# A change to a kernel

A Trainium2 kernel in Tile for eight cores. Each change is traced through the code before it is run; then its result is given, and at the end why.

## The inputs

From the reference program:

~~~python
D_MODEL = 1024
BATCH = 1
SEQ = 512
DEPTH = 1
EPS = 1e-5
GLA_HEADS = 4
GLA_DK = 128
GLA_DV = 256
GLA_RANK = 16
GLA_TAU = 16.0
GLA_CHUNK = 64
GLA_QK_DIM = GLA_HEADS * GLA_DK
GLA_V_DIM = GLA_HEADS * GLA_DV
SSD_DINNER = 2 * D_MODEL
SSD_HEADDIM = 64
SSD_HEADS = SSD_DINNER // SSD_HEADDIM
SSD_GROUPS = 4
SSD_HPG = SSD_HEADS // SSD_GROUPS
SSD_STATE = 128
SSD_CONV = 4
SSD_CONV_PAD = (1, 2)
SSD_CHUNK = 64
SSD_BC_DIM = SSD_GROUPS * SSD_STATE
SSD_CONV_DIM = SSD_DINNER + 2 * SSD_BC_DIM
N_EXPERTS = 32
TOP_K = 4
D_FF = D_MODEL
SWIGLU_LIMIT = 7.0
SWIGLU_ALPHA = 1.702
MOE_BLOCK = 128
IN_WIDTHS = (GLA_QK_DIM, GLA_QK_DIM, GLA_V_DIM, GLA_V_DIM, GLA_RANK, GLA_RANK,
             SSD_DINNER, SSD_CONV_DIM, 2 * SSD_HEADS, D_MODEL, D_MODEL)
D_IN_PROJ = sum(IN_WIDTHS)
kernel_name = 'hybrid_gla_ssd_moe_block'
_drawn_inputs = setup_float32
def setup_float32(seed: int = 0) -> dict:
    key = jax.random.key(0)
    ks = iter(jax.random.split(key, 32))
    nrm = lambda shape, scale: jax.random.normal(next(ks), shape, jnp.float32) * scale
    gain = lambda shape: 1.0 + nrm(shape, 0.02)
    L = DEPTH
    u = jax.random.uniform(next(ks), (2, L, SSD_HEADS), jnp.float32)
    dt0 = jnp.exp(u * (math.log(0.1) - math.log(0.001)) + math.log(0.001))
    dt_bias = dt0 + jnp.log(-jnp.expm1(-dt0))
    a_log = jnp.log(jax.random.uniform(next(ks), (2, L, SSD_HEADS), jnp.float32, 1.0, 16.0))
    return {
        'x': nrm((BATCH, SEQ, D_MODEL), 1.0),
        'norm_mix_g': gain((L, D_MODEL)),
        'w_in': nrm((L, D_MODEL, D_IN_PROJ), D_MODEL ** -0.5),
        'gla_fw2_f': nrm((L, GLA_RANK, GLA_QK_DIM), GLA_RANK ** -0.5),
        'gla_fb_f': nrm((L, GLA_QK_DIM), 0.1),
        'gla_fw2_b': nrm((L, GLA_RANK, GLA_QK_DIM), GLA_RANK ** -0.5),
        'gla_fb_b': nrm((L, GLA_QK_DIM), 0.1),
        'gla_norm_g': gain((L, GLA_DV)),
        'conv_w': nrm((L, SSD_CONV, SSD_CONV_DIM), SSD_CONV ** -0.5),
        'conv_b': nrm((L, SSD_CONV_DIM), 0.02),
        'dt_bias_f': dt_bias[0],
        'dt_bias_b': dt_bias[1],
        'a_log_f': a_log[0],
        'a_log_b': a_log[1],
        'ssd_d': 1.0 + nrm((L, SSD_HEADS), 0.1),
        'ssd_norm_g': gain((L, SSD_DINNER)),
        'w_up_gla': nrm((L, GLA_V_DIM, D_MODEL), GLA_V_DIM ** -0.5),
        'w_up_ssd': nrm((L, SSD_DINNER, D_MODEL), SSD_DINNER ** -0.5),
        'w_out': nrm((L, D_MODEL, D_MODEL), D_MODEL ** -0.5),
        'norm_ffn_g': gain((L, D_MODEL)),
        'w_router': nrm((L, D_MODEL, N_EXPERTS), D_MODEL ** -0.5),
        'b_router': nrm((L, N_EXPERTS), 0.01),
        'w1': nrm((L, N_EXPERTS, D_MODEL, 2 * D_FF), D_MODEL ** -0.5),
        'b1': nrm((L, N_EXPERTS, 2 * D_FF), 0.01),
        'w2': nrm((L, N_EXPERTS, D_FF, D_MODEL), D_FF ** -0.5),
        'b2': nrm((L, N_EXPERTS, D_MODEL), 0.01),
        'norm_final_g': gain((D_MODEL,)),
    }
def setup_float32(seed=0):
    import zlib
    import numpy as np
    out = dict(_drawn_inputs(seed))
    spreads = {}
    factors = {'gla_norm_g': 2.956, 'b1': 8.0, 'b2': 8.0, 'norm_final_g': 2.845}
    for name, (base, spread) in spreads.items():
        noise = np.random.default_rng([zlib.crc32(name.encode()), seed]).standard_normal(out[name].shape)
        drawn = base * np.exp(spread * noise) if base else spread * noise
        out[name] = jnp.asarray(drawn.astype(out[name].dtype))
    for name, factor in factors.items():
        out[name] = (out[name] * factor).astype(out[name].dtype)
    return out
def setup_inputs():
    return {k: jnp.asarray(v).astype(jnp.bfloat16) for k, v in setup_float32(0).items()}
~~~

## The kernel

This version passes the check below. Parts that the changes do not touch are left out, as marked.

~~~python
import numpy as np
import ml_dtypes
import concourse.bass as bass
from concourse import mybir
ACT = mybir.ActivationFunctionType
ALU = mybir.AluOpType
BF = mybir.dt.bfloat16
F32 = mybir.dt.float32
HF = mybir.dt.float16
EPS = 1e-5
EXT = 16384
CAP = 128
GROUPS = [list(range(8))]
C8 = ("core_a", "core_b", "hbm")
C4 = ("core_a", "core_b")
def input_shard_spec():
    return {
        "gla_fw2_f": (None, None, C4),
        "gla_fw2_b": (None, None, C4),
        "gla_fb_f": (None, C4),
        "gla_fb_b": (None, C4),
        "dt_bias_f": (None, C8),
# ... lines 23 to 62 left out
def kernel(tc, ins, outs):
# ... lines 64 to 75 left out
    with st:
# ... lines 77 to 80 left out
        def pst(shape=(128, 512), dt=F32):
            return ps.tile(list(shape), dt, tag="ps", name="ps")
        def after(later, earlier):
            tc.add_manual_dep(later.ins, earlier.ins.name, mybir.DependencyInfo(mybir.DependencyClass.NoSync, mybir.DependencyReason.DATA), reason="issue order")
        class Reg:
            def __init__(self, base, size):
                self.cur, self.end = base, base + size
            def tile(self, shape, dt, name, **kw):
                n = int(np.prod(shape[1:])) * (4 if dt == F32 else 2)
                o = self.cur
                self.cur = o + (n + 31) // 32 * 32
                assert self.cur <= self.end, (name, self.cur, self.end)
                return ov.tile(shape, dt, name=name, offset=o)
            def ring(self, shape, dt, name, bufs):
                return [self.tile(shape, dt, name + str(i)) for i in range(bufs)]
        SL = 16384
        def slot(i, n=1):
            return Reg(i * SL, n * SL)
        def chunk_src(e, nm):
            if nm == "c":
                w = ins["w2"][0, e].rearrange("(j k p) c -> j p k c", p=128, j=2)
                return [w[j] for j in range(2)]
            m = "ab".index(nm)
            w = ins["w1"][0, e].rearrange("(k p) (j m c) -> j m p k c", p=128, j=2, m=2)
            return [w[j, m] for j in range(2)]
        def chunk_dst(t, nm, j):
            return t[:, j * 4 : j * 4 + 4, :] if nm == "c" else t[:, :, j * 512 : (j + 1) * 512]
        order = [(0, "a"), (0, "b"), (1, "a"), (0, "c"), (1, "b"), (2, "a"), (1, "c"), (2, "b"), (3, "a"), (2, "c"), (3, "b"), (3, "c")]
        wt = {}
        def load_chunk(i, sl, gate=None):
            e, nm = order[i]
            t = slot(sl).tile([128, 8, 1024], BF, name="wc%d" % i)
            if gate is not None:
                g.tensor_copy(out=t[0:1, 0:8:4, 0:1000:600][:, :, 0:1] if nm == "c" else t[0:1, 0:1, 0:1024:512].rearrange("p k c -> p c k"), in_=gate)
            for j, src in enumerate(chunk_src(e, nm)):
                nc.sync.dma_start(out=chunk_dst(t, nm, j), in_=src)
            wt[e, nm] = t
        cb = cp.tile([128, 2048], BF, name="cb")
        cf = cp.tile([128, 168], F32, name="cf")
        identh = cp.tile([128, 128], HF, name="identh")
        nhalf = cp.tile([128, 4], F32, name="nhalf")
        g.memset(nhalf[:], -0.5)
        ncap = cp.tile([128, 1], F32, name="ncap")
        g.memset(ncap[:], -float(CAP))
        epsc = cp.tile([128, 1], F32, name="epsc")
        g.memset(epsc[:], EPS)
        rA = slot(2)
        x_sb = rA.tile([128, 4, 1024], BF, name="x_sb")
        xn = rA.tile([128, 4, 1024], HF, name="xn")
# ... lines 130 to 137 left out
        w_ld = rW.tile([128, 8, 40], BF, name="w_ld")
# ... lines 139 to 141 left out
        colb = cp.tile([128, 80], BF, name="colb")
        cols = cp.tile([128, 80], F32, name="cols")
        g.memset(colb[:], 0.0)
        cpos = [0]
        def col(src, n=1, parts=slice(0, 128), at=None):
            o = cpos[0] if at is None else at
            if at is None:
                cpos[0] += n
            g.dma_start(out=colb[parts, o : o + n], in_=src)
            return cols[:, o : o + n]
        p1 = lambda a: a.rearrange("(p o) -> p o", o=1)
        gmix = col(ins["norm_mix_g"][0].rearrange("(k p) -> p k", p=128), 8)
        i_g8 = v.tensor_copy(out=cols[:, 0:8], in_=colb[:, 0:8])
        def rsq(dst, src, n, eps, parts=128):
            v.tensor_scalar(out=dst, in0=src, scalar1=n, scalar2=eps, op0=ALU.mult, op1=ALU.add)
            w = dst.shape[-1]
            g.tensor_tensor(out=dst, in0=dst, in1=nhalf[0:parts, 0:w], op=ALU.pow)
        ss = ap.tile([128, 4], F32, name="ss")
        rstd = ap.tile([128, 4], F32, name="rstd")
        xnT = rX.tile([128, 8, 512], HF, name="xnT")
        junk = rW.tile([128, 1024], BF, name="junk")
        junk2 = rW.tile([128, 1024], BF, name="junk2")
# ... lines 164 to 181 left out
        o_ = cpos[0]
# ... lines 183 to 190 left out
        fw2 = cp.tile([32, 2, 128], BF, name="fw2")
# ... lines 192 to 196 left out
        ident = cb[:, 0:128]
# ... lines 198 to 203 left out
        def load_w(name, off, n):
            t = rW.tile([128, 8, n], BF, name=name)
            nc.sync.dma_start(out=t[:], in_=win[0, :, bass.ds(off, n)].rearrange("(kt p) c -> p kt c", p=128))
            return t
# ... lines 208 to 217 left out
        after(v.tensor_copy(out=cols[:, 8:12], in_=colb[:, 8:12]), i_xt)
# ... lines 219 to 225 left out
        cbx = cp.tile([1, 256], BF, name="cbx")
# ... lines 227 to 234 left out
        gfn = col(ins["norm_ffn_g"][0].rearrange("(k p) -> p k", p=128), 8)
        c3 = cpos[0]
        wr_b = cp.tile([128, 8, 32], BF, name="wr_b")
        g.dma_start(out=wr_b[:], in_=ins["w_router"][0].rearrange("(k p) c -> p k c", p=128))
        br_bc = cp.tile([64, 32], BF, name="br_bc")
        g.dma_start(out=br_bc[:], in_=ins["b_router"][0:1, :].partition_broadcast(64))
        x_own = cp.tile([64, 1024], BF, name="x_own")
        for q in range(4):
            g.dma_start(out=x_own[q * 16 : (q + 1) * 16, :], in_=ins["x"][0, bass.ds(pid * 16 + q * 128, 16), :])
        b2_sb = cp.tile([32, 1024], BF, name="b2_sb")
# ... lines 245 to 248 left out
        def projT(w, c0=0, n=128):
            p_ = pst()
            for k in range(8):
                pe.matmul(p_[0:n, :], lhsT=w[:, k, c0 : c0 + n], rhs=xnT[:, k, :], start=(k == 0), stop=(k == 7))
            return p_
        with tc.manual_schedule(engines={mybir.EngineType.PE}):
            p_ld = projT(w_ld, 0, 40)
            lrT = ap.tile([32, 512], HF, name="lrT")
            v.tensor_copy(out=lrT[:], in_=p_ld[0:32, :])
            R8 = slice(32, 40)
            ea = ap.tile([128, 1], F32, name="ea")
            s.activation(out=ea[R8, :], in_=dts[R8, 1:2], func=ACT.Exp)
            rw = rS.tile([128, 7, 512], F32, name="rw")
            LA, A_, B_, T1, T2, T3, DT = range(7)
            PC, T4 = T1, T2
            tinyc = ap.tile([128, 1], F32, name="tinyc")
            g.memset(tinyc[:], 1e-18)
            onec = ap.tile([128, 1], F32, name="onec")
            v.memset(onec[:], 1.0)
            def R(k):
                return rw[R8, k, :]
# ... lines 270 to 280 left out
            PA = ap.tile([128, 512], BF, name="PA")
            PB = ap.tile([128, 512], BF, name="PB")
# ... lines 283 to 293 left out
            rf = ap.tile([128, 12], F32, name="rf")
# ... lines 295 to 300 left out
            bd = ap.tile([128, 8, 4], F32, name="bd")
# ... lines 302 to 305 left out
            def silu2(dst, p_):
                th = th_r[thc[0] % 2]
                thc[0] += 1
                w = p_.shape[-1]
                acts.append(s.activation(out=th[:, 0:w], in_=p_, func=ACT.Tanh, scale=0.5))
                v.scalar_tensor_tensor(out=dst, in0=th[:, 0:w], scalar=1.0, in1=p_, op0=ALU.add, op1=ALU.mult)
            q_ps = projT(w_q)
            qT = ap.tile([128, 512], HF, name="qT")
            s.activation(out=qT[:], in_=q_ps[:], func=ACT.Copy, scale=128.0 ** -0.5)
            k_ps = projT(w_k)
            kT = ap.tile([128, 512], HF, name="kT")
            v.tensor_copy(out=kT[:], in_=k_ps[:])
            gw = rX.tile([128, 4, 512], F32, name="gw")
            bc_ = ap.tile([128, 2, 2, 8], F32, name="bc_")
# ... lines 320 to 339 left out
            xp = ap.tile([128, 4, 516], HF, name="xp")
            dg = ap.tile([128, 4, 4, 128], BF, name="dg")
# ... lines 342 to 356 left out
            v_sb = ap.tile([128, 4, 128], HF, name="v_sb")
            v.tensor_copy(out=v_sb[:].rearrange("p t c -> p (t c)"), in_=v_ps[:])
            pl = cp.tile([128, 4, 512], HF, name="pl")
# ... lines 360 to 365 left out
            onesf = ap.tile([128, 128], F32, name="onesf")
            v.memset(onesf[:], 1.0)
            pe.matmul(p_r[:, 0:32], lhsT=onesf[R8, :], rhs=bd[R8].rearrange("p r i -> p (r i)"), start=True, stop=True)
            arefB = ap.tile([128, 8, 4], F32, name="arefB")
# ... lines 370 to 375 left out
            alT = ap.tile([128, 4, 8], F32, name="alT")
            beT = ap.tile([128, 4, 4, 8], F32, name="beT")
# ... lines 378 to 389 left out
            zs = ap.tile([128, 4, 256], HF, name="zs")
# ... lines 391 to 397 left out
            w_us = slot(3, 2).tile([128, 16, 1024], BF, name="w_us")
            w_ug = slot(5).tile([128, 8, 1024], BF, name="w_ug")
            w_o = slot(6).tile([128, 8, 1024], BF, name="w_o")
# ... lines 401 to 407 left out
            BC = ap.tile([128, 2, 512], HF, name="BC")
            xb_ = ap.tile([128, 512], F32, name="xb_")
# ... lines 410 to 415 left out
            xs2 = ap.tile([128, 4, 256], HF, name="xs2")
# ... lines 417 to 440 left out
            CBs = ap.tile([128, 4, 512], HF, name="CBs")
# ... lines 442 to 448 left out
            ld = ap.tile([128, 2, 512], F32, name="ld")
            rG = Reg(ap.cur, 10752)
            qd = ap.tile([128, 2, 512], BF, name="qd")
            kd = ap.tile([128, 2, 512], BF, name="kd")
            qo = ap.tile([128, 2, 3, 128], HF, name="qo")
            ko = ap.tile([128, 2, 768], HF, name="ko")
            kofs = {}
            for d in range(2):
                L = cum[d]
# ... lines 458 to 465 left out
                for n in range(3):
                    I = n + 1 if d == 0 else n
                    bl = slice(I * 128, (I + 1) * 128)
                    s.activation(out=qo[:, d, n, :], in_=L[:, bl], func=ACT.Exp, scale=sq, bias=bc_[:, d, pq, 4 + n : 5 + n])
                    lo, hi = (0, 128 * I) if d == 0 else (128 * (I + 1), 512)
                    i_es = s.activation(out=ko[:, d, off : off + hi - lo], in_=L[:, lo:hi], func=ACT.Exp, scale=-sq, bias=bc_[:, d, 1 - pq, 4 + n : 5 + n])
                    v.tensor_tensor(out=ko[:, d, off : off + hi - lo], in0=kT[:, lo:hi], in1=ko[:, d, off : off + hi - lo], op=ALU.mult)
                    kofs[d, I] = off - lo
                    off += hi - lo
                q0 = 128 if d == 0 else 0
                v.tensor_tensor(out=qo[:, d].rearrange("p n i -> p (n i)"), in0=qT[:, q0 : q0 + 384], in1=qo[:, d].rearrange("p n i -> p (n i)"), op=ALU.mult)
            h4 = lambda a: a.rearrange("p j (h c) -> p j h c", h=4)
            xbt = ap.tile([128, 2, 6, 256], BF, name="xbt")
            xofs = {}
            for d in range(2):
                off = 0
                for n in range(3):
                    I = n + 1 if d == 0 else n
                    lo, hi = (0, I) if d == 0 else (I + 1, 4)
                    for J in range(lo, hi):
                        (v if (J + n) % 2 == 0 else g).tensor_tensor(
                            out=xbt[:, d, off + J - lo, :].rearrange("p (h c) -> p h c", h=4),
                            in0=xs2[:, J, :].rearrange("p (h c) -> p h c", h=4),
                            in1=beT[:, I, J, d * 4 : d * 4 + 4].unsqueeze(2).to_broadcast([128, 4, 64]),
                            op=ALU.mult,
                        )
                    xofs[d, I] = off - lo
                    off += hi - lo
            Dx = ap.tile([128, 4, 4, 64], BF, name="Dx")
            dbf = ap.tile([128, 4], F32, name="dbf")
            after(v.tensor_scalar(out=dbf[:], in0=dbc[:], scalar1=0.5, scalar2=None, op0=ALU.mult), i_dt)
            for t in range(4):
                g.tensor_tensor(out=Dx[:, t], in0=xs2[:, t, :].rearrange("p (h c) -> p h c", h=4), in1=dbf[:].unsqueeze(2).to_broadcast([128, 4, 64]), op=ALU.mult)
            Wd = rC.tile([128, 4, 512], BF, name="Wd")
            for h in range(4):
                for I in range(4):
                    v.tensor_tensor(out=Wd[:, h, I * 128 : I * 128 + 128], in0=es_r[2 * h][:, I * 128 : I * 128 + 128], in1=CBs[:, I, I * 128 : I * 128 + 128], op=ALU.mult)
            ya_r = ap.ring([128, 2, 4, 64], F32, "ya", 2)
            y1_r = rC.ring([128, 256], F32, "y1", 2)
            y2h = rC.tile([128, 4, 256], HF, name="y2h")
            for I in range(4):
                yd = pst((128, 256))
                for h in range(4):
                    pe.matmul(yd[:, h * 64 : (h + 1) * 64], lhsT=Wd[:, h, I * 128 : (I + 1) * 128], rhs=xs2[:, I, h * 64 : (h + 1) * 64], start=(h == 0), stop=False)
                yo = pst()
                ds_ = [d for d in range(2) if (I > 0 if d == 0 else I < 3)]
                for d in ds_:
                    lo, hi = (0, I) if d == 0 else (I + 1, 4)
                    for J in range(lo, hi):
                        pe.matmul(yo[:, d * 256 : (d + 1) * 256], lhsT=CBs[:, J, I * 128 : (I + 1) * 128], rhs=xbt[:, d, xofs[d, I] + J, :], start=(J == lo), stop=(J == hi - 1))
                ya, y1 = ya_r[I % 2], y1_r[I % 2]
                pe.matmul(yd[:], lhsT=ident, rhs=Dx[:, I].rearrange("p h c -> p (h c)"), start=False, stop=True)
                d0, d1 = ds_[0], ds_[-1] + 1
                v.tensor_tensor(
                    out=ya[:, d0:d1],
                    in0=yo[:, d0 * 256 : d1 * 256].rearrange("p (d h c) -> p d h c", d=d1 - d0, h=4),
                    in1=alT[:, I, d0 * 4 : d1 * 4].rearrange("p (d h) -> p d h", h=4).unsqueeze(3).to_broadcast([128, d1 - d0, 4, 64]),
                    op=ALU.mult,
                )
# ... lines 525 to 529 left out
            xoT = cp.tile([128, 512], BF, name="xoT")
            p_ = pst((128, 512), BF)
            for k in range(8):
                pe.transpose(p_[:, k * 64 : (k + 1) * 64], x_own[:, k * 128 : (k + 1) * 128], ident[0:64, 0:64])
            v.tensor_copy(out=xoT[:], in_=p_[:])
            b1r = cp.tile([64, 128], BF, name="b1r")
            g.dma_start(out=b1r[:], in_=ins["b1"][0].rearrange("e (f p) -> (e f) p", p=128))
            b1c = cp.tile([128, 4, 16], F32, name="b1c")
            p_ = pst((128, 512), BF)
            pe.transpose(p_[:, 0:64], b1r[:], ident[0:64, 0:64])
            v.tensor_copy(out=b1c[:].rearrange("p e f -> p (e f)"), in_=p_[:, 0:64])
            v.tensor_scalar(out=b1c[:, :, 8:16], in0=b1c[:, :, 8:16], scalar1=1.0, scalar2=None, op0=ALU.add)
            wr = cp.tile([128, 8, 32], F32, name="wr")
            after(v.tensor_tensor(out=wr[:], in0=wr_b[:], in1=gfn.unsqueeze(2).to_broadcast([128, 8, 32]), op=ALU.mult), i_dt)
            yT = cp.tile([128, 2, 512], HF, name="yT")
            for c in range(2):
                p_ = pst((128, 512), HF)
                for I in range(4):
                    pe.transpose(p_[:, I * 128 : (I + 1) * 128], y2h[:, I, c * 128 : (c + 1) * 128], identh[:])
                if c == 0:
                    s.copy(out=yT[:, c, :], in_=p_[:])
                else:
                    v.tensor_copy(out=yT[:, c, :], in_=p_[:])
            yx = cp.tile([128, 8, 2, 64], HF, name="yx")
# ... lines 554 to 558 left out
            S_sb = ap.tile([128, 4, 512], HF, name="S_sb")
            df = [pst(), pst()]
            for d in range(2):
                for I in range(4):
                    bl = slice(I * 128, (I + 1) * 128)
                    pe.matmul(df[d][:, bl], lhsT=kd[:, d, bl], rhs=qd[:, d, bl], start=True, stop=True)
            dm = ap.tile([128, 2, 512], HF, name="dm")
            for d, m in ((0, maskf), (1, maskb)):
                v.tensor_tensor(out=r4(dm[:, d]), in0=r4(df[d][:]), in1=m.unsqueeze(1).to_broadcast([128, 4, 128]), op=ALU.mult)
            for J in range(4):
                p_ = pst()
                for I in range(4):
                    bl = slice(I * 128, (I + 1) * 128)
                    if I == J:
                        continue
                    d = 0 if I > J else 1
                    n = I - 1 if d == 0 else I
                    o = kofs[d, I] + J * 128
                    pe.matmul(p_[:, bl], lhsT=ko[:, d, o : o + 128], rhs=qo[:, d, n, :], start=True, stop=True)
                if J > 0:
                    s.copy(out=S_sb[:, J, 0 : J * 128], in_=p_[:, 0 : J * 128])
                if J < 3:
                    v.tensor_copy(out=S_sb[:, J, (J + 1) * 128 :], in_=p_[:, (J + 1) * 128 :])
                bl = slice(J * 128, (J + 1) * 128)
                v.tensor_tensor(out=S_sb[:, J, bl], in0=dm[:, 0, bl], in1=dm[:, 1, bl], op=ALU.add)
            o_ps = pst()
            for J in range(4):
                pe.matmul(o_ps[:], lhsT=v_sb[:, J, :], rhs=S_sb[:, J, :], start=(J == 0), stop=(J == 3))
            s.copy(out=pl[:, 3, :], in_=o_ps[:])
            plx = cp.tile([128, 8, 4, 64], HF, name="plx")
            with tc.collective(replica_groups=GROUPS, shared_outs=[plx[:]], sems=1) as cc:
                inc = 0
                for c in range(4):
                    inc += cc.remote_dma_broadcast_einops(plx[:, :, c, :], pl[:, c, :], remote_sem=cc.sems[0], rearrange="R P (q S p) -> S P R (q p)", sizes=dict(q=4, p=16))
                cc.wait_inc(cc.sems[0], inc, acquire=[plx[:]])
        bp = Reg(8 * SL, 3 * SL + EXT)
        bq = Reg(10 * SL, SL + EXT)
        def norm_rst(sq, n, scale, name):
            p_ = pst()
            for i in range(n):
                pe.matmul(p_[:, 0:256], lhsT=ones, rhs=sq[:, :, i, :], start=(i == 0), stop=(i == n - 1))
            r_ = rG.tile([128, 256], F32, name=name)
            i_ = s.activation(out=r_[:], in_=p_[:, 0:256], func=ACT.Ln, scale=scale, bias=epsc[:, 0:1])
            after(i_, i_pl)
            s.activation(out=r_[:], in_=r_[:], func=ACT.Exp, scale=-0.5)
            return r_
        i_pl = s.preload_act_table_set("natural_log_exp_and_others")
        for a_ in acts + [i_es, i_tn]:
            after(i_pl, a_)
        sqy = bq.tile([128, 1024], BF, name="sqy")
        s.activation(out=sqy[:], in_=yx[:].rearrange("p r c t -> p (r c t)"), func=ACT.Square)
        rsy = norm_rst(sqy[:].rearrange("p (g h t) -> p g h t", g=4, h=4), 4, 0.25 / 512, "rsy")
        yg = bq.tile([128, 16, 64], F32, name="yg")
        yg16 = bq.tile([128, 16, 64], HF, name="yg16")
        v.tensor_tensor(out=yg[:], in0=yx[:].rearrange("p r c t -> p (r c) t"), in1=sng.unsqueeze(2).to_broadcast([128, 16, 64]), op=ALU.mult)
        v.tensor_tensor(out=yg16[:].rearrange("p (g h) t -> p g h t", h=4), in0=yg[:].rearrange("p (g h) t -> p g h t", h=4), in1=rsy[:].rearrange("p (g t) -> p g t", g=4).unsqueeze(2).to_broadcast([128, 4, 4, 64]), op=ALU.mult)
        load_chunk(3, 7, gate=yx[0:1, 0, 0:2, 0:1])
        pp = pst()
# ... lines 617 to 619 left out
        sqo = rG.tile([128, 512], BF, name="sqo")
# ... lines 621 to 624 left out
        og = rG.tile([128, 8, 64], F32, name="og")
        og16 = rG.tile([128, 8, 64], HF, name="og16")
        v.tensor_tensor(out=og[:], in0=o_in, in1=plx[:, :, 2, :], op=ALU.mult)
        v.tensor_tensor(out=og[:].rearrange("p (g h) t -> p g h t", h=2), in0=og[:].rearrange("p (g h) t -> p g h t", h=2), in1=gng.unsqueeze(1).unsqueeze(3).to_broadcast([128, 4, 2, 64]), op=ALU.mult)
        v.tensor_tensor(out=og16[:].rearrange("p (g h) t -> p g h t", h=2), in0=og[:].rearrange("p (g h) t -> p g h t", h=2), in1=rso[:].rearrange("p (g t) -> p g t", g=4).unsqueeze(2).to_broadcast([128, 4, 2, 64]), op=ALU.mult)
        pg = pst()
        for m in range(8):
            for k in range(8):
                pe.matmul(pg[:, m * 64 : (m + 1) * 64], lhsT=w_ug[:, k, m * 128 : (m + 1) * 128], rhs=og16[:, k, :], start=(k == 0), stop=(k == 7))
        m1 = rG.tile([128, 8, 64], F32, name="m1")
        v.scalar_tensor_tensor(out=m1[:], in0=plx[:, :, 0, :], scalar=1.0, in1=g8(pg[:]), op0=ALU.add, op1=ALU.mult)
        m2 = bq.tile([128, 8, 64], F32, name="m2")
        mx = bp.tile([128, 8, 64], HF, name="mx")
# ... lines 638 to 641 left out
        gfin_bc = bp.tile([64, 1024], BF, name="gfin_bc")
# ... lines 643 to 647 left out
        hT = bq.tile([128, 8, 64], F32, name="hT")
        hTf = hT[:].rearrange("p k t -> p (k t)")
        v.scalar_tensor_tensor(out=hTf, in0=p_h[:], scalar=0.5, in1=xoT[:], op0=ALU.mult, op1=ALU.add)
        sqh = bq.tile([128, 8, 64], BF, name="sqh")
# ... lines 652 to 660 left out
        hs = bp.tile([64, 8], F32, name="hs")
        s.activation(out=hs[:, 0:1], in_=p_l[0:64, 32:33], func=ACT.Ln, scale=1.0 / 1024, bias=epsc[0:64, 0:1])
        s.activation(out=hs[:, 1:2], in_=hs[:, 0:1], func=ACT.Exp, scale=-0.5)
        pay = bp.tile([64, 1024], HF, name="pay")
        s.activation(out=pay[:, 0:512], in_=p_t[0][0:64, :], func=ACT.Copy, scale=hs[:, 1:2])
        v.tensor_scalar(out=pay[:, 512:1024], in0=p_t[1][0:64, :], scalar1=hs[:, 1:2], scalar2=None, op0=ALU.mult)
        lg = bq.tile([64, 32], F32, name="lg")
        v.scalar_tensor_tensor(out=lg[:], in0=p_l[0:64, 0:32], scalar=hs[:, 1:2], in1=br_bc[:], op0=ALU.mult, op1=ALU.add)
        m8 = bp.tile([64, 8], F32, name="m8")
        v.max(out=m8[:], in_=lg[:])
        nmx = bp.tile([64, 1], F32, name="nmx")
        v.tensor_scalar(out=nmx[:], in0=m8[:, 0:1], scalar1=-1.0, scalar2=None, op0=ALU.mult)
        el = bq.tile([64, 32], F32, name="el")
        s.activation(out=el[:], in_=lg[:], func=ACT.Exp, bias=nmx[:, 0:1])
        v.scalar_tensor_tensor(out=el[:], in0=lg[:], scalar=m8[:, 3:4], in1=el[:], op0=ALU.is_ge, op1=ALU.mult, accum_out=hs[:, 2:3])
        v.reciprocal(out=hs[:, 3:4], in_=hs[:, 2:3])
        payg = bp.tile([64, 32], HF, name="payg")
        v.tensor_scalar(out=payg[:], in0=el[:], scalar1=hs[:, 3:4], scalar2=None, op0=ALU.mult)
        rE = Reg(bp.cur, 8192)
        ev = bp.tile([128, 4, 1024], HF, name="ev")
        eg = bp.tile([128, 4, 32], HF, name="eg")
        with tc.collective(replica_groups=GROUPS, shared_outs=[ev[:], eg[:]], sems=2) as cc:
            inc = cc.remote_dma_broadcast_einops(ev[:], pay[:], remote_sem=cc.sems[0], repeat="R (q p) f -> S (R p) q f", sizes=dict(q=4))
            inc2 = cc.remote_dma_broadcast_einops(eg[:], payg[:], remote_sem=cc.sems[1], repeat="R (q p) f -> S (R p) q f", sizes=dict(q=4))
            cc.wait_inc(cc.sems[1], inc2, acquire=[eg[:]])
            cc.wait_inc(cc.sems[0], inc, acquire=[ev[:]])
        h = bp.tile([64, 1024], F32, name="h")
        s.copy(out=h[:, 0:512], in_=p_t[0][0:64, :])
        v.tensor_copy(out=h[:, 512:1024], in_=p_t[1][0:64, :])
        p_ = pst((128, 512), HF)
        pe.transpose(p_[0:32, 0:64], payg[:], identh[0:64, 0:64])
        gT = bp.tile([32, 64], HF, name="gT")
        s.copy(out=gT[:], in_=p_[0:32, 0:64])
        Gl = bp.tile([128, 4, 4], HF, name="Gl")
        v.tensor_copy(out=Gl[:], in_=eg[:, :, bass.ds(pidv * 4, 4)])
        M = bp.tile([128, 4, 4], HF, name="M")
# ... lines 697 to 700 left out
        Mf = M[:].rearrange("p q e -> p (q e)")
        pe.matmul(p_p[:, 0:16], lhsT=upper, rhs=Mf, start=True, stop=False)
        for q in range(3):
            pe.matmul(p_p[:, (q + 1) * 4 : 16], lhsT=ones, rhs=M[:, q : q + 1, :].to_broadcast([128, 3 - q, 4]), start=False, stop=(q == 2))
        pm = bp.tile([128, 16], F32, name="pm")
        v.scalar_tensor_tensor(out=pm[:], in0=p_p[:, 0:16], scalar=1.0, in1=Mf, op0=ALU.add, op1=ALU.mult)
        P = bp.tile([128, 4, 4, 128], HF, name="P")
        xg = bp.tile([128, 8, 512], BF, name="xg")
        gs = bp.tile([128, 4], F32, name="gs")
        PT = bp.tile([128, 4, 512], HF, name="PT")
        act_r = bp.ring([128, 8, 128], HF, "act", 2)
        gt_r = bp.ring([128, 512], F32, "gt", 2)
        ln_r = bp.ring([128, 512], HF, "ln", 2)
        tht_r = bp.ring([128, 512], HF, "tht", 2)
        Yg = bp.tile([128, 4, 1024], HF, name="Yg")
        for m in range(2):
            g.memset(gt_r[m][:], 0.0)
            g.memset(ln_r[m][:], 0.0)
        p_n = pst()
        for q in range(4):
            pe.matmul(p_n[:, 0:4], lhsT=ones, rhs=M[:, q, :], start=(q == 0), stop=(q == 3))
        cnt4 = bp.tile([128, 4], mybir.dt.int32, name="cnt4")
        v.tensor_scalar(out=cnt4[:], in0=p_n[:, 0:4], scalar1=1.0, scalar2=float(CAP), op0=ALU.max, op1=ALU.min)
        def build_P(e):
            for q in range(4):
                v.tensor_scalar(out=P[:, q, e, :], in0=iota1, scalar1=pm[:, q * 4 + e : q * 4 + e + 1], scalar2=None, op0=ALU.is_equal)
        regs = {}
        def load_lengths(eng, e):
            n = eng.value_load(cnt4[0:1, e : e + 1], min_val=1, max_val=CAP)
            r = eng.shape_register(e)
            regs[eng, e] = (r, eng.move_shape([r], [[(1, n)]]))
        def gather(e):
            p_x = [pst(), pst()]
            for k in range(8):
                for q in range(4):
                    pe.matmul(p_x[k // 4][:, (k % 4) * 128 : (k % 4) * 128 + 128], lhsT=ev[:, q, k * 128 : (k + 1) * 128], rhs=P[:, q, e, :], start=(q == 0), stop=(q == 3))
            se = slice(e * 128, (e + 1) * 128)
            v.tensor_tensor(out=xg[:, 0:4, se], in0=p_x[0][:].rearrange("p (k s) -> p k s", k=4), in1=gfn[:, 0:4].unsqueeze(2).to_broadcast([128, 4, 128]), op=ALU.mult)
            for k in range(4, 8):
                s.activation(out=xg[:, k, se], in_=p_x[1][:, (k - 4) * 128 : (k - 3) * 128], func=ACT.Copy, scale=gfn[:, k : k + 1])
        def gates():
            p_g = pst()
            for e in range(4):
                for q in range(4):
                    pe.matmul(p_g[:, e : e + 1], lhsT=P[:, q, e, :], rhs=Gl[:, q, e : e + 1], start=(q == 0), stop=(q == 3))
            v.tensor_scalar(out=gs[:], in0=p_g[:, 0:4], scalar1=0.5, scalar2=None, op0=ALU.mult)
        def transpose_P(e):
            p_ = pst((128, 512), HF)
            for q in range(4):
                pe.transpose(p_[:, q * 128 : (q + 1) * 128], P[:, q, e, :], identh[:])
            s.copy(out=PT[:, e, :], in_=p_[:])
        def first(e, m, w, dyn):
            act = act_r[e % 2]
            def sh(eng, a):
                return a.shape_from_register(regs[eng, e][0]) if dyn else a
            def order_(i, eng):
                if dyn:
                    after(i, regs[eng, e][1])
            pgt, pln = pst(), pst()
            for j, p_ in ((0, pgt), (1, pln)):
                for f in range(4):
                    c = j * 512 + f * 128
                    for k in range(8):
                        order_(pe.matmul(sh(pe, p_[:, f * 128 : (f + 1) * 128]), lhsT=w[:, k, c : c + 128], rhs=sh(pe, xg[:, k, e * 128 : (e + 1) * 128]), start=(k == 0), stop=(k == 7)), pe)
            gt, ln, th = gt_r[m], ln_r[m], tht_r[m]
            for f in range(4):
                fb = slice(f * 128, (f + 1) * 128)
                order_(v.tensor_scalar(out=sh(v, gt[:, fb]), in0=sh(v, pgt[:, fb]), scalar1=b1c[:, e, m * 4 + f : m * 4 + f + 1], scalar2=7.0, op0=ALU.add, op1=ALU.min), v)
            s.activation(out=th[:], in_=gt[:], func=ACT.Tanh, scale=0.851)
            for f in range(4):
                fb = slice(f * 128, (f + 1) * 128)
                order_(v.tensor_scalar(out=sh(v, ln[:, fb]), in0=sh(v, pln[:, fb]), scalar1=b1c[:, e, 8 + m * 4 + f : 9 + m * 4 + f], scalar2=8.0, op0=ALU.add, op1=ALU.min), v)
            v.scalar_tensor_tensor(out=gt[:], in0=th[:], scalar=1.0, in1=gt[:], op0=ALU.add, op1=ALU.mult)
            v.scalar_tensor_tensor(out=act[:, m * 4 : m * 4 + 4, :].rearrange("p f s -> p (f s)"), in0=ln[:], scalar=-6.0, in1=gt[:], op0=ALU.max, op1=ALU.mult)
        def second(e, wc):
            for n in range(2):
                p_ = pst()
                for f in range(8):
                    pe.matmul(p_[:], lhsT=act_r[e % 2][:, f, :], rhs=wc[:, f, n * 512 : (n + 1) * 512], start=(f == 0), stop=(f == 7))
                s.activation(out=Yg[:, e, n * 512 : (n + 1) * 512], in_=p_[:], func=ACT.Copy, scale=gs[:, e : e + 1])
        def combine(p_, n, q, es):
            for e in es:
                pe.matmul(p_[:], lhsT=PT[:, e, q * 128 : (q + 1) * 128], rhs=Yg[:, e, n * 512 : (n + 1) * 512], start=(e == 0), stop=(e == 3))
            return p_
        Ma = bq.tile([128, 4, 32], HF, name="Ma")
        g.tensor_scalar(out=Ma[:], in0=eg[:], scalar1=0.0, scalar2=None, op0=ALU.is_gt)
        p_c = pst()
        for q in range(4):
            pe.matmul(p_c[:, 0:32], lhsT=ones, rhs=Ma[:, q, :], start=(q == 0), stop=(q == 3))
        cnt = bp.tile([128, 33], F32, name="cnt")
        cnti = bp.tile([128, 2], mybir.dt.int32, name="cnti")
        s.activation(out=cnt[:, 0:32], in_=p_c[:, 0:32], func=ACT.Relu, bias=ncap[:, 0:1], accum_out=cnt[:, 32:33])
        s.copy(out=cnti[:, 0:1], in_=cnt[:, 32:33])
        for e in range(4):
            build_P(e)
        w_ = lambda e, nm: wt[e, nm]
        h2 = h
        tail = Reg(3 * SL, 3 * SL)
        part = [tail.tile([128, 4, 512], HF, "part%d" % n) for n in range(2)]
        rv = [tail.tile([64, 512], HF, "rv%d" % n) for n in range(2)]
        fin = [tail.tile([64, 512], F32, "fin%d" % n) for n in range(2)]
        fg = [tail.tile([64, 512], F32, "fg%d" % n) for n in range(2)]
        fo = [tail.tile([64, 512], BF, "fo%d" % n) for n in range(2)]
        jk = [tail.tile([64, 512], BF, "jkk%d" % n) for n in range(2)]
        fall = [tail.tile([128, 4, 512], BF, "fall%d" % n) for n in range(2)]
        def put(n, q, p_):
            if q % 2 == 0:
                v.tensor_copy(out=part[n][:, q, :], in_=p_[:])
            else:
                s.copy(out=part[n][:, q, :], in_=p_[:])
        with tc.manual_schedule(engines={mybir.EngineType.PE}):
            load_lengths(pe, 0)
            load_lengths(v, 0)
            gather(0)
            for e in range(1, 4):
                load_lengths(pe, e)
                load_lengths(v, e)
            first(0, 0, w_(0, "a"), True)
            load_chunk(8, 0)
            gather(1)
            first(0, 1, w_(0, "b"), True)
            load_chunk(9, 1)
            gates()
            first(1, 0, w_(1, "a"), True)
            load_chunk(10, 2)
            transpose_P(0)
            second(0, w_(0, "c"))
            load_chunk(11, 7)
            gather(2)
            first(1, 1, w_(1, "b"), True)
            transpose_P(1)
            first(2, 0, w_(2, "a"), True)
            second(1, w_(1, "c"))
            gather(3)
            first(2, 1, w_(2, "b"), True)
            transpose_P(2)
            transpose_P(3)
            for n in range(2):
                nb = slice(n * 512, (n + 1) * 512)
                p_ = pst()
                pe.matmul(p_[0:64, :], lhsT=gT[:], rhs=b2_sb[:, nb], start=True, stop=True)
                v.tensor_tensor(out=h2[:, nb], in0=p_[0:64, :], in1=h[:, nb], op=ALU.add)
            first(3, 0, w_(3, "a"), True)
            second(2, w_(2, "c"))
            first(3, 1, w_(3, "b"), True)
            acc = [combine(pst(), 0, q, range(3)) for q in range(4)]
            second(3, w_(3, "c"))
            for q in range(4):
                put(0, q, combine(acc[q], 0, q, [3]))
            for q in range(4):
                put(1, q, combine(pst(), 1, q, range(4)))
        def reduce_scatter(dst, src, n):
            with tc.collective(replica_groups=GROUPS, shared_ins=[src[:]], shared_outs=[dst[:]], sems=1, stream=n) as cc:
                inc = cc.remote_dma_broadcast_einops(dst[:], src[:], remote_sem=cc.sems[0], reduce="R (S p) q f -> S (q p) f", op=ALU.add, sizes=dict(q=4))
                cc.wait_inc(cc.sems[0], inc, acquire=[dst[:]])
# ... lines 856 to 858 left out
        ow = [slot(i).tile([128, 8, 1024], BF, name="ow%d" % i) for i in range(3)]
        rvo = [tail.tile([64, 512], HF, "rvo%d" % n) for n in range(2)]
        parto = [tail.tile([128, 4, 512], HF, "parto%d" % n) for n in range(2)]
        with tc.If(nover > 0):
            for n in range(2):
                g.memset(parto[n][:], 0.0)
            with tc.For_i(0, 512 // CAP - 1):
# ... lines 866 to 868 left out
                gates()
                for e in range(4):
                    transpose_P(e)
                    for nm, t in zip("abc", ow):
                        for j, src in enumerate(chunk_src(e, nm)):
                            nc.sync.dma_start(out=chunk_dst(t, nm, j), in_=src)
                    gather(e)
                    for m in range(2):
                        first(e, m, ow[m], False)
                    second(e, ow[2])
                for n in range(2):
                    for q in range(4):
                        p_ = combine(pst(), n, q, range(4))
                        v.tensor_tensor(out=parto[n][:, q, :], in0=parto[n][:, q, :], in1=p_[:], op=ALU.add)
            for n in range(2):
                nb = slice(n * 512, (n + 1) * 512)
                reduce_scatter(rvo[n], parto[n], n)
                v.tensor_tensor(out=h2[:, nb], in0=rvo[n][:], in1=h2[:, nb], op=ALU.add)
        for n in range(2):
            nb = slice(n * 512, (n + 1) * 512)
            v.tensor_tensor(out=fin[n][:], in0=rv[n][:], in1=h2[:, nb], op=ALU.add)
            s.activation(out=jk[n][:], in_=fin[n][:], func=ACT.Square, accum_out=hs[:, 4 + n : 5 + n])
            if n == 1:
                v.tensor_tensor(out=hs[:, 6:7], in0=hs[:, 4:5], in1=hs[:, 5:6], op=ALU.add)
                rsq(hs[:, 6:7], hs[:, 6:7], 1.0 / 1024, EPS, 64)
            v.tensor_tensor(out=fg[n][:], in0=fin[n][:], in1=gfin_bc[:, nb], op=ALU.mult)
        v.tensor_scalar(out=fo[0][:], in0=fg[0][:], scalar1=hs[:, 6:7], scalar2=None, op0=ALU.mult)
        s.activation(out=fo[1][:], in_=fg[1][:], func=ACT.Copy, scale=hs[:, 6:7])
        with tc.collective(replica_groups=GROUPS, shared_outs=[fall[0][:], fall[1][:]], sems=2) as cc:
            incs = [cc.remote_dma_broadcast_einops(fall[n][:], fo[n][:], remote_sem=cc.sems[n], repeat="R (q p) f -> S (R p) q f", sizes=dict(q=4)) for n in range(2)]
            for n in range(2):
                cc.wait_inc(cc.sems[n], incs[n], acquire=[fall[n][:]])
        for n in range(2):
            for q2 in range(2):
                (nc.sync if q2 == 0 else nc.scalar).dma_start(
                    out=out[0, q2 * 256 : (q2 + 1) * 256, n * 512 : (n + 1) * 512].rearrange("(q p) f -> p q f", p=128),
                    in_=fall[n][:, q2 * 2 : q2 * 2 + 2, :],
                )
~~~

## The check

Each version is built for the chip and then run in the instruction-level simulator with its race detector on. The run must end, and the outputs must be finite and agree with the reference within bounds. A version can fail by a data race, a semaphore race, a deadlock, NaN or inf, wrong values, a read of memory that it has not written, or a refusal by the build. The simulator fills memory that was never written with NaN and refuses most reads of bytes that still belong to an earlier tile. Tile gives a tile its slot at its first write; tiles of one tag take their slots in the order in which the code first writes them, while other ready work may be reordered; a deadlock over slots is found when the kernel is built.

## Change 1, to the kernel above

~~~diff
--- before.py
+++ after.py
@@ -704,15 +704,17 @@
             pe.matmul(p_p[:, (q + 1) * 4 : 16], lhsT=ones, rhs=M[:, q : q + 1, :].to_broadcast([128, 3 - q, 4]), start=False, stop=(q == 2))
         pm = bp.tile([128, 16], F32, name="pm")
         v.scalar_tensor_tensor(out=pm[:], in0=p_p[:, 0:16], scalar=1.0, in1=Mf, op0=ALU.add, op1=ALU.mult)
-        P = bp.tile([128, 4, 4, 128], HF, name="P")
+        P = bp.tile([128, 4, 4, 128], BF, name="P")
         xg = bp.tile([128, 8, 512], BF, name="xg")
         gs = bp.tile([128, 4], F32, name="gs")
-        PT = bp.tile([128, 4, 512], HF, name="PT")
-        act_r = bp.ring([128, 8, 128], HF, "act", 2)
+        PT = bp.tile([128, 4, 512], BF, name="PT")
+        act_r = bp.ring([128, 8, 128], BF, "act", 2)
         gt_r = bp.ring([128, 512], F32, "gt", 2)
         ln_r = bp.ring([128, 512], HF, "ln", 2)
         tht_r = bp.ring([128, 512], HF, "tht", 2)
         Yg = bp.tile([128, 4, 1024], HF, name="Yg")
+        yt = pl[:, 0:2, :].rearrange("p a (c s) -> p (a c) s", s=128)
+        g.memset(pl[:, 0:2, :], 0.0)
         for m in range(2):
             g.memset(gt_r[m][:], 0.0)
             g.memset(ln_r[m][:], 0.0)
@@ -729,15 +731,28 @@
             n = eng.value_load(cnt4[0:1, e : e + 1], min_val=1, max_val=CAP)
             r = eng.shape_register(e)
             regs[eng, e] = (r, eng.move_shape([r], [[(1, n)]]))
-        def gather(e):
+        def sh(eng, e, a):
+            return a.shape_from_register(regs[eng, e][0])
+        def gather(e, dyn=True):
             p_x = [pst(), pst()]
             for k in range(8):
                 for q in range(4):
-                    pe.matmul(p_x[k // 4][:, (k % 4) * 128 : (k % 4) * 128 + 128], lhsT=ev[:, q, k * 128 : (k + 1) * 128], rhs=P[:, q, e, :], start=(q == 0), stop=(q == 3))
+                    o_, i_ = p_x[k // 4][:, (k % 4) * 128 : (k % 4) * 128 + 128], P[:, q, e, :]
+                    m_ = pe.matmul(sh(pe, e, o_) if dyn else o_, lhsT=ev[:, q, k * 128 : (k + 1) * 128], rhs=sh(pe, e, i_) if dyn else i_, start=(q == 0), stop=(q == 3))
+                    if dyn:
+                        after(m_, regs[pe, e][1])
             se = slice(e * 128, (e + 1) * 128)
-            v.tensor_tensor(out=xg[:, 0:4, se], in0=p_x[0][:].rearrange("p (k s) -> p k s", k=4), in1=gfn[:, 0:4].unsqueeze(2).to_broadcast([128, 4, 128]), op=ALU.mult)
-            for k in range(4, 8):
-                s.activation(out=xg[:, k, se], in_=p_x[1][:, (k - 4) * 128 : (k - 3) * 128], func=ACT.Copy, scale=gfn[:, k : k + 1])
+            for k in range(8):
+                o_, i_ = xg[:, k, se], p_x[k // 4][:, (k % 4) * 128 : (k % 4) * 128 + 128]
+                eng = v if k < 4 else s
+                if dyn:
+                    o_, i_ = sh(eng, e, o_), sh(eng, e, i_)
+                if k < 4:
+                    m_ = v.tensor_scalar(out=o_, in0=i_, scalar1=gfn[:, k : k + 1], scalar2=None, op0=ALU.mult)
+                else:
+                    m_ = s.activation(out=o_, in_=i_, func=ACT.Copy, scale=gfn[:, k : k + 1])
+                if dyn:
+                    after(m_, regs[eng, e][1])
         def gates():
             p_g = pst()
             for e in range(4):
@@ -745,13 +760,13 @@
                     pe.matmul(p_g[:, e : e + 1], lhsT=P[:, q, e, :], rhs=Gl[:, q, e : e + 1], start=(q == 0), stop=(q == 3))
             v.tensor_scalar(out=gs[:], in0=p_g[:, 0:4], scalar1=0.5, scalar2=None, op0=ALU.mult)
         def transpose_P(e):
-            p_ = pst((128, 512), HF)
+            p_ = pst((128, 512), BF)
             for q in range(4):
-                pe.transpose(p_[:, q * 128 : (q + 1) * 128], P[:, q, e, :], identh[:])
+                pe.transpose(p_[:, q * 128 : (q + 1) * 128], P[:, q, e, :], ident)
             s.copy(out=PT[:, e, :], in_=p_[:])
         def first(e, m, w, dyn):
             act = act_r[e % 2]
-            def sh(eng, a):
+            def sd(eng, a):
                 return a.shape_from_register(regs[eng, e][0]) if dyn else a
             def order_(i, eng):
                 if dyn:
@@ -761,15 +776,15 @@
                 for f in range(4):
                     c = j * 512 + f * 128
                     for k in range(8):
-                        order_(pe.matmul(sh(pe, p_[:, f * 128 : (f + 1) * 128]), lhsT=w[:, k, c : c + 128], rhs=sh(pe, xg[:, k, e * 128 : (e + 1) * 128]), start=(k == 0), stop=(k == 7)), pe)
+                        order_(pe.matmul(sd(pe, p_[:, f * 128 : (f + 1) * 128]), lhsT=w[:, k, c : c + 128], rhs=sd(pe, xg[:, k, e * 128 : (e + 1) * 128]), start=(k == 0), stop=(k == 7)), pe)
             gt, ln, th = gt_r[m], ln_r[m], tht_r[m]
             for f in range(4):
                 fb = slice(f * 128, (f + 1) * 128)
-                order_(v.tensor_scalar(out=sh(v, gt[:, fb]), in0=sh(v, pgt[:, fb]), scalar1=b1c[:, e, m * 4 + f : m * 4 + f + 1], scalar2=7.0, op0=ALU.add, op1=ALU.min), v)
+                order_(v.tensor_scalar(out=sd(v, gt[:, fb]), in0=sd(v, pgt[:, fb]), scalar1=b1c[:, e, m * 4 + f : m * 4 + f + 1], scalar2=7.0, op0=ALU.add, op1=ALU.min), v)
             s.activation(out=th[:], in_=gt[:], func=ACT.Tanh, scale=0.851)
             for f in range(4):
                 fb = slice(f * 128, (f + 1) * 128)
-                order_(v.tensor_scalar(out=sh(v, ln[:, fb]), in0=sh(v, pln[:, fb]), scalar1=b1c[:, e, 8 + m * 4 + f : 9 + m * 4 + f], scalar2=8.0, op0=ALU.add, op1=ALU.min), v)
+                order_(v.tensor_scalar(out=sd(v, ln[:, fb]), in0=sd(v, pln[:, fb]), scalar1=b1c[:, e, 8 + m * 4 + f : 9 + m * 4 + f], scalar2=8.0, op0=ALU.add, op1=ALU.min), v)
             v.scalar_tensor_tensor(out=gt[:], in0=th[:], scalar=1.0, in1=gt[:], op0=ALU.add, op1=ALU.mult)
             v.scalar_tensor_tensor(out=act[:, m * 4 : m * 4 + 4, :].rearrange("p f s -> p (f s)"), in0=ln[:], scalar=-6.0, in1=gt[:], op0=ALU.max, op1=ALU.mult)
         def second(e, wc):
@@ -778,6 +793,23 @@
                 for f in range(8):
                     pe.matmul(p_[:], lhsT=act_r[e % 2][:, f, :], rhs=wc[:, f, n * 512 : (n + 1) * 512], start=(f == 0), stop=(f == 7))
                 s.activation(out=Yg[:, e, n * 512 : (n + 1) * 512], in_=p_[:], func=ACT.Copy, scale=gs[:, e : e + 1])
+        def second_T(e, wc):
+            act = act_r[e % 2]
+            p_y = [pst(), pst()]
+            for c in range(8):
+                cb_ = slice((c % 4) * 128, (c % 4) * 128 + 128)
+                for f in range(8):
+                    after(pe.matmul(sh(pe, e, p_y[c // 4][:, cb_]), lhsT=wc[:, f, c * 128 : (c + 1) * 128], rhs=sh(pe, e, act[:, f, :]), start=(f == 0), stop=(f == 7)), regs[pe, e][1])
+                if c < 4:
+                    after(v.tensor_copy(out=sh(v, e, yt[:, c, :]), in_=sh(v, e, p_y[0][:, cb_])), regs[v, e][1])
+                else:
+                    after(s.activation(out=sh(s, e, yt[:, c, :]), in_=sh(s, e, p_y[1][:, cb_]), func=ACT.Copy), regs[s, e][1])
+        def second_back(e):
+            p_ = pst((128, 1024), HF)
+            for c in range(8):
+                pe.transpose(p_[:, c * 128 : (c + 1) * 128], yt[:, c, :], identh[:])
+            s.activation(out=Yg[:, e, 0:512], in_=p_[:, 0:512], func=ACT.Copy, scale=gs[:, e : e + 1])
+            v.tensor_scalar(out=Yg[:, e, 512:1024], in0=p_[:, 512:1024], scalar1=gs[:, e : e + 1], scalar2=None, op0=ALU.mult)
         def combine(p_, n, q, es):
             for e in es:
                 pe.matmul(p_[:], lhsT=PT[:, e, q * 128 : (q + 1) * 128], rhs=Yg[:, e, n * 512 : (n + 1) * 512], start=(e == 0), stop=(e == 3))
@@ -811,10 +843,12 @@
         with tc.manual_schedule(engines={mybir.EngineType.PE}):
             load_lengths(pe, 0)
             load_lengths(v, 0)
+            load_lengths(s, 0)
             gather(0)
             for e in range(1, 4):
                 load_lengths(pe, e)
                 load_lengths(v, e)
+                load_lengths(s, e)
             first(0, 0, w_(0, "a"), True)
             load_chunk(8, 0)
             gather(1)
@@ -824,14 +858,16 @@
             first(1, 0, w_(1, "a"), True)
             load_chunk(10, 2)
             transpose_P(0)
-            second(0, w_(0, "c"))
+            second_T(0, w_(0, "c"))
             load_chunk(11, 7)
             gather(2)
+            second_back(0)
             first(1, 1, w_(1, "b"), True)
             transpose_P(1)
             first(2, 0, w_(2, "a"), True)
-            second(1, w_(1, "c"))
+            second_T(1, w_(1, "c"))
             gather(3)
+            second_back(1)
             first(2, 1, w_(2, "b"), True)
             transpose_P(2)
             transpose_P(3)
@@ -841,8 +877,9 @@
                 pe.matmul(p_[0:64, :], lhsT=gT[:], rhs=b2_sb[:, nb], start=True, stop=True)
                 v.tensor_tensor(out=h2[:, nb], in0=p_[0:64, :], in1=h[:, nb], op=ALU.add)
             first(3, 0, w_(3, "a"), True)
-            second(2, w_(2, "c"))
+            second_T(2, w_(2, "c"))
             first(3, 1, w_(3, "b"), True)
+            second_back(2)
             acc = [combine(pst(), 0, q, range(3)) for q in range(4)]
             second(3, w_(3, "c"))
             for q in range(4):
@@ -872,7 +909,7 @@
                     for nm, t in zip("abc", ow):
                         for j, src in enumerate(chunk_src(e, nm)):
                             nc.sync.dma_start(out=chunk_dst(t, nm, j), in_=src)
-                    gather(e)
+                    gather(e, False)
                     for m in range(2):
                         first(e, m, ow[m], False)
                     second(e, ow[2])
@@ -888,9 +925,11 @@
             nb = slice(n * 512, (n + 1) * 512)
             v.tensor_tensor(out=fin[n][:], in0=rv[n][:], in1=h2[:, nb], op=ALU.add)
             s.activation(out=jk[n][:], in_=fin[n][:], func=ACT.Square, accum_out=hs[:, 4 + n : 5 + n])
-            if n == 1:
-                v.tensor_tensor(out=hs[:, 6:7], in0=hs[:, 4:5], in1=hs[:, 5:6], op=ALU.add)
-                rsq(hs[:, 6:7], hs[:, 6:7], 1.0 / 1024, EPS, 64)
+            if n == 0:
+                v.tensor_scalar(out=hs[:, 6:7], in0=hs[:, 4:5], scalar1=1.0 / 1024, scalar2=EPS, op0=ALU.mult, op1=ALU.add)
+            else:
+                s.activation(out=hs[:, 7:8], in_=hs[:, 5:6], func=ACT.Ln, scale=1.0 / 1024, bias=hs[:, 6:7])
+                s.activation(out=hs[:, 6:7], in_=hs[:, 7:8], func=ACT.Exp, scale=-0.5)
             v.tensor_tensor(out=fg[n][:], in0=fin[n][:], in1=gfin_bc[:, nb], op=ALU.mult)
         v.tensor_scalar(out=fo[0][:], in0=fg[0][:], scalar1=hs[:, 6:7], scalar2=None, op0=ALU.mult)
         s.activation(out=fo[1][:], in_=fg[1][:], func=ACT.Copy, scale=hs[:, 6:7])
~~~

### Trace

1. Hunks in order.
   - P, PT and `act_r` go from HF to BF, same shapes. `yt` becomes a [128, 8, 128] view of `pl[:, 0:2, :]`, and a GpSimd memset zeroes those bytes.
   - `sh` moves outward with an `e` argument. `gather` gains `dyn`: matmuls and evacuations run n columns. The four-block `tensor_tensor` becomes four `tensor_scalar`.
   - `transpose_P` uses a BF PSUM tile and `ident`.
   - `first` renames its helper to `sd`.
   - `second_T` and `second_back` are new, each on tag "ps".
   - Lengths are also loaded for `s`. Experts 0 to 2 use the new pair; expert 3 keeps `second`.
   - The overflow loop calls `gather(e, False)`.
   - The final norm uses Ln and Exp on `hs[:, 6:8]`.

2. Dtypes. Are the mixed 16-bit operands and the transposes consistent? P holds 0 or 1 from `is_equal`, exact in BF. `gather` pairs `ev` HF with P BF, `gates` P BF with Gl HF, `combine` PT BF with Yg HF. A 16-bit mix already stood in `second` (act HF, wc BF). `transpose_P` has input P, `ident = cb[:, 0:128]` and output all BF, so the output keeps the input dtype, as the Trainium skill's PSUM page asks of a transpose. `act_r` in BF holds products bounded by roughly 14 × 8 and rounds at 2^-9, the weights' own precision.

3. Space. `Reg.tile` charges 2 bytes for both HF and BF, so no offset moves, and `yt` takes no new bytes. `pst((128, 1024), HF)` is 1024 × 2 = 2048 bytes, exactly one bank. Nothing grows.

4. The view. `pl[:, 0:2, :]` has a = 2 and 512 = 4 × 128; merging (a c) gives strides 512 and 128, so c = 0 starts at 0, c = 4 at 512, c = 7 at 896. It is regular, and dim 0 stays the partitions.

5. Does the memset of `pl` overtake a reader? The printed reader is the broadcast `pl[:, c, :]` to `plx`, with c = 0 and 1 in the reused half. The source is a local operand of a DMA, and Tile records that read and places the write-after-read wait on the memset. Later math reads `plx`, as in `in0=plx[:, :, 0, :]`, not `pl`. This is the first printed reuse of a broadcast's source, so it rests on that tracking; `wait_inc` alone covers incoming data. Some writers of `pl` are left out, but they precede the broadcast in code order.

6. Lengths. For e = 0, `load_lengths(s, 0)` stands before `gather(0)`, and experts 1 to 3 load before `gather(1)`. `regs[s, e]` therefore exists at every use. n comes from `cnt4`, clamped to 1..128. Each dynamic instruction carries `after(..., regs[eng, e][1])` for its own engine: pe, v for k < 4, s for k ≥ 4. Those edges keep issue order behind the move on the same engine.

7. Columns of `xg`, say n = 70. PE writes columns 0..69 of each 128-block in p_x, and v and s copy columns 0..69 to `xg[:, k, se]`. `first(..., True)` reads `xg` through the same register, 70 columns. Columns 70..127 stay unwritten and unread. In the overflow branch `gather(e, False)` writes all 128 before the static `first`. Multiplying k by `gfn[:, k : k + 1]` equals the removed broadcast multiply.

8. Tail columns of act. gt and ln are memset to zero, and act is written over all 128 columns, from zeros or older finite values. `second_T` reads only 70. For expert 3 the static `second` reads all 128, each finite; slots past the count get `gs` = 0 because their P columns are zero.

9. `second_T(0)`. For c = 0, f = 0..7 accumulate `wc[:, f, 0:128]` against act, giving output partition d and column slot. c = 3 uses columns 384..511 of p_y[0], c = 4 starts p_y[1], c = 7 ends it. Does a start at c = 1 ruin c = 0? The skill's PSUM page says `first_mm` clears the bank's bits, not data, and c = 0's group ended with its stop, so its sum stays. Does v reading c = 0 collide with PE writing c = 1 in that bank? Both belong to one tile, and Tile's bank tracking orders the two engines. That costs time only.

10. `second_back(0)`. Eight transposes place yt[d, c, slot] at p_[slot, c × 128 + d], matching Yg's layout. Are unwritten yt columns NaN? The memset zeroed all eight blocks; later experts leave finite old values. Transposed tail rows meet gs = 0 and PT rows of zero. Each HF output run is 128 elements from a 256-byte boundary, so pairs fill whole words. A transpose overwrites, so no stale bits matter. Unscaled results of order tens fit HF.

11. Reuse of yt. PE order is second_T(0), gather(2), second_back(0), first(1,1), ..., second_T(1), ..., second_back(1), first(2,1), ..., second_T(2), first(3,1), second_back(2). Each back precedes the next T, and v and s writes after PE reads are ordinary tracked hazards. act_r[0] is read in second_T(0) before first(2,0); act_r[1] in second_T(1) before first(3,0). `load_chunk(11, 7)` overwrites (0, "c") only after second_T(0) in code.

12. Tag "ps". Can slots run out? At most two banks per gather, first or second_T, and one per second_back, each with evacuations already named. Before `acc` takes four, second_back(2) has its evacuations, waiting on nothing later on PE. `second(3)` then takes one at a time, as before. No cycle forms.

13. Names. Inside `first` all printed uses are `sd` with two arguments; `sh` is used with three elsewhere. `cb_` does not shadow `cb`, nor `yt` `yT`.

14. Final norm. n = 0 writes hs6 = s0/1024 + EPS; n = 1 gives Ln(s1/1024 + hs6) in hs7, then Exp(-0.5 hs7) in hs6. `hs` is [64, 8], so column 7 exists. The skill's ScalarE page puts exp and ln in one set, and a missing set is loaded before its use. The removed pow took the same value to -0.5. fo reads hs6 after Exp in code order.

15. Forecast. No printed line yields a fault. The riskiest access is the memset of `pl[:, 0:2, :]` against the earlier broadcast, closed by Tile's tracking of that `pl[:, c, :]` read. Next is ScalarE taking a register shape, on which the Trainium skill does not say. A pass is expected.

Verdict before the run: it passes the check (chance of passing: 75 in 100).

### Result

The version passed the check.

## Why change 1 passed

A near version read memory that it had not written, or went out of bounds:

~~~text
concourse.bass_interp.WorkerFailure: Worker process crashed during simulation: 1 (exit code 1), 2 (exit code 1), 3 (exit code 1), 4 (exit code 1), 5 (exit code 1), 6 (exit code 1), 7 (exit code 1), 8 (exit code 1)
Worker 1 raised RuntimeError: Attempt to read data for psum tensor ps_1451 (id: 73) accessed memory that's potentially conflicting with
- ps_1199 (line 82, id: 65)
(The other workers' errors are in this exception's `raised`, and on stderr.)
~~~

From that version to this one:

~~~diff
--- before.py
+++ after.py
@@ -743,7 +743,15 @@
                         after(m_, regs[pe, e][1])
             se = slice(e * 128, (e + 1) * 128)
-            v.tensor_tensor(out=xg[:, 0:4, se], in0=p_x[0][:].rearrange("p (k s) -> p k s", k=4), in1=gfn[:, 0:4].unsqueeze(2).to_broadcast([128, 4, 128]), op=ALU.mult)
-            for k in range(4, 8):
-                s.activation(out=xg[:, k, se], in_=p_x[1][:, (k - 4) * 128 : (k - 3) * 128], func=ACT.Copy, scale=gfn[:, k : k + 1])
+            for k in range(8):
+                o_, i_ = xg[:, k, se], p_x[k // 4][:, (k % 4) * 128 : (k % 4) * 128 + 128]
+                eng = v if k < 4 else s
+                if dyn:
+                    o_, i_ = sh(eng, e, o_), sh(eng, e, i_)
+                if k < 4:
+                    m_ = v.tensor_scalar(out=o_, in0=i_, scalar1=gfn[:, k : k + 1], scalar2=None, op0=ALU.mult)
+                else:
+                    m_ = s.activation(out=o_, in_=i_, func=ACT.Copy, scale=gfn[:, k : k + 1])
+                if dyn:
+                    after(m_, regs[eng, e][1])
         def gates():
             p_g = pst()
~~~

The riskiest place is the evacuation in `gather`. With `dyn` true, `pe.matmul(sh(pe, e, o_) ...)` fills only the first n columns of each 128-column block of `p_x`, n being between 1 and `CAP`. A reader of the whole block would also touch columns that no matmul of this tile wrote.

The version that passes reads through the same count: `o_, i_ = sh(eng, e, o_), sh(eng, e, i_)`, one instruction for each k, on `v` for k below 4 and on `s` above. `load_lengths(s, 0)` gives ScalarE its register before `gather(0)`. The dynamic `first` then reads the same n columns of `xg`, so its tail stays unread.

The near version kept `in0=p_x[0][:].rearrange("p (k s) -> p k s", k=4)` and static 128-column activations. Its message reports a read of psum tensor `ps_1451` on memory potentially conflicting with `ps_1199`: the bank's earlier tile still owned the unwritten columns. The only lines that differ are these evacuations. The message does not name the instruction; it is the static `tensor_tensor` or one of the static activations, since every other read also stands in the version that passed.

The deciding rule is the checker's, stated with the check and shown by the message: most reads of bytes that still belong to an earlier tile are refused, and such an evacuation's read is one of them.

The trace in hindsight. Step 7 decided it: "PE writes columns 0..69 of each 128-block in p_x, and v and s copy columns 0..69". Step 15 ranked the `pl` memset riskiest; the near run failed on PSUM reads instead.

Step 2 is false in "products bounded by roughly 14 × 8": that holds for live columns only. A tail column of `gt` that an earlier, longer expert left is multiplied by 1 + tanh again, so 14 can become 28, 56, 112, and the product with 8 about 896. It stays finite and is gated by zero.

Step 12 rested on the left-out pool lines; the build settles its slot doubt. The pass also settles, for the simulator, the tracking of the `pl` read and ScalarE's register shape. Chip behaviour is not run.

To carry over. When a matmul's output is shortened to a register count, check that each PSUM evacuation of that tile reads the same count on its own engine, since a static read reaches columns that still belong to the bank's earlier tile.
